# A change to a kernel

A Trainium2 kernel in Tile. Each change is traced through the code before it is run; then its result is given, and at the end why.

## The inputs

From the reference program:

~~~python
D_MODEL = 1024
BATCH = 1
SEQ = 512
DEPTH = 1
CHUNK = 128
A_GROUPS = 8
A_WIDTH = 1024
A_GROUP_DIM = A_WIDTH // A_GROUPS
N_HEADS = 8
N_KV_HEADS = 2
HEAD_DIM = 128
IDX_HEADS = 8
IDX_DIM = 64
TOPK_MAX = 256
Q_BLOCK = 128
ROPE_THETA = 500000.0
ROT_DIM = HEAD_DIM // 4
IDX_ROT_DIM = IDX_DIM // 4
D_FF = -(-8 * D_MODEL // (3 * 256)) * 256
EPS = 1e-6
NEG_INF = -1e30
IN_SIZES = (A_WIDTH, A_WIDTH, N_HEADS * HEAD_DIM, N_KV_HEADS * HEAD_DIM,
            N_KV_HEADS * HEAD_DIM, IDX_HEADS * IDX_DIM, IDX_DIM, IDX_HEADS,
            D_MODEL, D_MODEL)
IN_COLS = sum(IN_SIZES)
kernel_name = "hybrid_gated_gmlp_dsa_block"
_drawn_inputs = setup_inputs
def setup_inputs(seed: int = 0) -> dict:
    key = jax.random.key(seed)
    ks = jax.random.split(key, 24)
    f32 = jnp.float32
    nrm = lambda k_, shape, scale: jax.random.normal(k_, shape, f32) * scale
    d = D_MODEL
    x = jax.random.normal(ks[0], (BATCH, SEQ, d), f32)
    c = jax.random.normal(ks[1], (BATCH, d), f32)
    offset = jax.random.randint(ks[2], (BATCH, 1), 0, 1024, dtype=jnp.int32)
    positions = offset + jnp.arange(SEQ, dtype=jnp.int32)[None, :]
    return {
        "x": x,
        "c": c,
        "positions": positions,
        "w_ada": nrm(ks[3], (DEPTH, d, 6 * d), 0.5 * d ** -0.5),
        "b_ada": nrm(ks[4], (DEPTH, 6 * d), 0.02),
        "norm1_g": 1.0 + nrm(ks[5], (DEPTH, d), 0.02),
        "w_in": nrm(ks[6], (DEPTH, d, IN_COLS), d ** -0.5),
        "gmlp_ln_g": 1.0 + nrm(ks[7], (DEPTH, A_WIDTH), 0.02),
        "gmlp_ln_b": nrm(ks[8], (DEPTH, A_WIDTH), 0.02),
        "gmlp_w_s": nrm(ks[9], (DEPTH, A_GROUPS, CHUNK, CHUNK), 0.5 * CHUNK ** -0.5),
        "gmlp_b_s": 1.0 + nrm(ks[10], (DEPTH, A_GROUPS, CHUNK), 0.02),
        "idx_k_ln_g": 1.0 + nrm(ks[11], (DEPTH, IDX_DIM), 0.02),
        "idx_k_ln_b": nrm(ks[12], (DEPTH, IDX_DIM), 0.02),
        "w_proj_a": nrm(ks[13], (DEPTH, A_WIDTH, d), A_WIDTH ** -0.5),
        "w_proj_b": nrm(ks[14], (DEPTH, N_HEADS * HEAD_DIM, d), (N_HEADS * HEAD_DIM) ** -0.5),
        "w_out": nrm(ks[15], (DEPTH, d, d), d ** -0.5),
        "norm2_g": 1.0 + nrm(ks[16], (DEPTH, d), 0.02),
        "w_ffn_in": nrm(ks[17], (DEPTH, d, 2 * D_FF), d ** -0.5),
        "w_ffn_out": nrm(ks[18], (DEPTH, D_FF, d), D_FF ** -0.5),
        "final_norm_g": 1.0 + nrm(ks[19], (d,), 0.02),
    }
def setup_inputs(seed=0):
    import zlib
    import numpy as np
    out = dict(_drawn_inputs(seed))
    spreads = {}
    factors = {'b_ada': 2.858,
     'norm1_g': 8.0,
     'gmlp_ln_g': 8.0,
     'gmlp_ln_b': 8.0,
     'gmlp_b_s': 8.0,
     'idx_k_ln_g': 8.0,
     'idx_k_ln_b': 8.0,
     'norm2_g': 8.0,
     'final_norm_g': 2.837}
    for name, (base, spread) in spreads.items():
        noise = np.random.default_rng([zlib.crc32(name.encode()), seed]).standard_normal(out[name].shape)
        drawn = base * np.exp(spread * noise) if base else spread * noise
        out[name] = __import__('jax').numpy.asarray(drawn.astype(out[name].dtype))
    for name, factor in factors.items():
        out[name] = (out[name] * factor).astype(out[name].dtype)
    return out
~~~

## The kernel

This version passes the check below. Parts that the changes do not touch are left out, as marked.

~~~python
import math
from collections import deque
from contextlib import ExitStack
import concourse.bass as bass
import concourse.tile as tile
from concourse import mybir
from concourse._compat import with_exitstack
F32 = mybir.dt.float32
F32R = mybir.dt.float32r
I32 = mybir.dt.int32
AF = mybir.ActivationFunctionType
OP = mybir.AluOpType
AX = mybir.AxisListType
S = 512
D = 1024
# ... lines 16 to 20 left out
TAKEN = -3.39e38
NEG = -1e30
@with_exitstack
def block_kernel(ctx: ExitStack, tc: tile.TileContext, x, positions, w_ada_t, w_in,
# ... lines 25 to 27 left out
    T, V, A, P, SY = nc.tensor, nc.vector, nc.scalar, nc.gpsimd, nc.sync
    ctx.enter_context(tc.manual_schedule())
    base = ctx.enter_context(tc.tile_pool(name="base", bufs=1))
    psum = ctx.enter_context(tc.tile_pool(name="psum", bufs=1, space=bass.MemoryType.PSUM))
    x, out = x[0], out[0]
    w_in, w_ffn_in, w_ffn_out = w_in[0], w_ffn_in[0], w_ffn_out[0]
    w_pa, w_pb, w_o = w_proj_a[0], w_proj_b[0], w_out[0]
# ... lines 35 to 46 left out
    st = dict(prep=0, limit=1 << 30, stop=1 << 30, ok=set())
# ... lines 48 to 50 left out
    def add_w(src, kts, c0, n, lo=None, where=None):
        stream.append(dict(kind="w", src=src, kts=kts, c0=c0, n=n, lo=lo or V, where=where))
        wseq.append(len(stream) - 1)
        return len(stream) - 1
    def add_s(g, kh):
        stream.append(dict(kind="s", g=g, kh=kh))
        return len(stream) - 1
    def add_m(dma, fn, early=False, mid=True):
        stream.append(dict(kind="m", fn=fn, dma=dma, early=early, mid=not early and mid))
        return len(stream) - 1
    def issue(i):
        e = stream[i]
        if e["kind"] == "m" and e["early"]:
            k = mrot[0]
            mrot[0] += 1
            tag = ("G0", "G1", "S2_2", "S2_3", "k_hi", "k_lo", "v_hi", "v_lo")[k % 8]
            raw = (base if tag in ("S2_2", "S2_3") else mid).tile([128, 1024], F32, name="eraw", tag=tag, bufs=1)
        elif e["kind"] == "m" and e["mid"]:
            raw = (base if e["mid"][0] == "X" else mid).tile([128, 1024], F32, name="mraw", tag=e["mid"], bufs=1)
        else:
            raw = base.tile([128, 1024], F32, name="raw", tag="raw", bufs=RAWB)
        e["raw"] = raw
        if e["kind"] == "m":
            e["dma"](raw)
            return
        if e["kind"] == "s":
            r, c = e["kh"] * 512, 4168 + 256 * e["g"]
            SY.dma_start(raw.rearrange("p (j n) -> p j n", j=4),
                         w_in[r:r + 512, c:c + 256].rearrange("(j p) n -> p j n", p=128))
            return
        k0, nk, n = e["kts"][0], len(e["kts"]), e["n"]
        src = e["src"][k0 * 128:(k0 + nk) * 128, :]
# ... lines 83 to 85 left out
        for c0, cn in (e["c0"] if isinstance(e["c0"], tuple) else ((e["c0"], n),)):
            SY.dma_start(v[:, :, o:o + cn], src[:, c0:c0 + cn].rearrange("(j p) n -> p j n", p=128))
            o += cn
    def prep(i):
        e = stream[i]
        if e["kind"] == "m":
            e["fn"](e["raw"])
            return
        if e["kind"] == "s":
            (ga_c, ga_d)[e["kh"]](e["g"])
            return
        m = len(e["kts"]) * e["n"]
# ... lines 98 to 103 stand in the diff
            pool = base if e["where"].startswith("S1") else ffn[0]
            t = pool.tile([128, 2, 1024], F32R, name="wx", tag=e["where"], bufs=1)
            hi, lo = t[:, 0], t[:, 1]
        if i == W1[0]:
            A.activation(hi[:, :256], e["raw"][:, :256], AF.Copy)
            V.tensor_copy(hi[:, 256:m], e["raw"][:, 256:m])
        else:
            A.activation(hi[:, :m], e["raw"][:, :m], AF.Copy)
        if e["lo"] == "dma":
            A.activation(lo[:, :m], e["raw"][:, :m], AF.Copy, scale=-1.0)
            P.dma_start(lo[:, :m], e["raw"][:, :m], accum_op=OP.add)
        elif e["lo"] == "later":
            e["do"] = lambda: V.tensor_sub(lo[:, :m], e["raw"][:, :m], f(hi[:, :m]))
        else:
            e["lo"].tensor_sub(lo[:, :m], e["raw"][:, :m], f(hi[:, :m]))
        chunk[i] = (e["view"](hi), e["view"](lo))
    def ensure(upto):
        upto = min(upto, len(stream) - 1, st["limit"] - 1, st["stop"] - 1)
        while True:
            for i in range(st["prep"], min(st["prep"] + 16, len(stream), st["limit"])):
# ... lines 124 to 127 left out
                elif stream[i]["kind"] != "m" or not stream[i]["mid"]:
                    break
            if st["prep"] > upto:
                break
            prep(st["prep"])
            st["prep"] += 1
    def room(i):
        e = stream[i]
        pend = stream[st["prep"]:i]
        if e["kind"] == "m" and e["early"]:
            return sum(p["kind"] == "m" for p in pend) < 8
        if e["kind"] == "m" and e["mid"]:
            if e["mid"] in ("A1", "A2", "G0", "X2", "X3"):
                return (e["mid"] in st["ok"] and len(pend) <= 3
# ... lines 142 to 162 left out
    for i in (3, 2, 1):
        base.tile([128, 8], F32, name="m8", tag=f"m8_{i}", bufs=1)
    base.tile([128, 8], F32, name="mx", tag="mx", bufs=3)
    base.tile([128, 64], F32, name="fill")
    s2a = base.tile([128, 16 + 2048], F32R, name="s2a")
    hraw = base.tile([128, 128 + 4096], F32, name="hraw", tag="s2b", bufs=1)
    s2b = []
    cb = base.tile([128, 1024], F32, name="cb")
    def s2home(k, shift=0, name="s2"):
# ... lines 172 to 174 left out
        if k > 3:
            if not s2b:
                s2b.append(base.tile([128, 128 + 4096], F32R, name="s2b", tag="s2b", bufs=1))
            o = 128 + 1024 * (k - 4) + shift
            return s2b[0][:, o:o + 1024]
        return base.tile([128, 1024], F32R, name=name, tag=f"S2_{k}", bufs=1)[:, :]
    mid_stack = ExitStack()
    mid = mid_stack.enter_context(tc.tile_pool(name="mid", bufs=1))
# ... lines 183 to 185 left out
        mid.tile([128, 1024], F32, name="eraw", tag=t, bufs=1)
    bst = mid.tile([128, 4, 24], F32, name="bst")
    mid.tile([128, 16], F32, name="fill2")
# ... lines 189 to 191 left out
    mid.tile([128, 1024], F32, name="p0", tag="P0", bufs=1)
    def mod_col(sec, kt):
        o = slice(kt, kt + 1)
        dst, scale, add = ((G1[:, 0, o], 1.0, bsh1[:, o]), (G1[:, 1, o], n1c[:, o], bsc1[:, o]),
                           (Gc[:, 0, o], 1.0, bg1[:, o]), (Gc[:, 1, 8 + kt:9 + kt], 1.0, bsh2[:, o]),
                           (Gc[:, 1, o], n2c[:, o], bsc2[:, o]), (Gc[:, 0, 8 + kt:9 + kt], 1.0, bg2[:, o]))[sec]
        def dma(raw):
            r = sec * D + kt * 128
            (A if sec == 5 else SY).dma_start(raw, w_ada_t[r:r + 128, :])
        def fn(raw):
            V.tensor_tensor_reduce(out=raw, in0=raw, in1=cb, scale=scale, scalar=add, op0=OP.mult, op1=OP.add,
                                   accum_out=dst)
            if sec in (2, 5) and kt % 4 == 3:
                sec_done.append((sec, kt // 4, tick[0] + 2 if sec == 2 else 0))
        return dma, fn
    def group(src, c0, n=256, K=8, mods=None, dma=(), where=None, nm=1, mraw="A2"):
        ids = []
        for k0 in range(0, K, 4):
            ids.append(add_w(src, list(range(k0, min(K, k0 + 4))), c0, n,
                             "dma" if k0 // 4 in dma else V, where.pop(0) if where else None))
            for _ in range(nm if isinstance(nm, int) else nm[k0 // 4]):
                m = next(mods, None) if mods is not None else None
                if m is not None:
                    add_m(*m, mid=mods is mm_ and mraw)
                    if mraw == "A2" and mods is mm_:
                        stream[-1]["mid"] = ("A2", "G0")[mid2[0] % 2]
                        mid2[0] += 1
        return ids
    W1M, W1 = [], []
    mods1 = [iter([mod_col(s, u) for s in (1, 0)]) for u in range(8)]
    for c in "00w11w22w33w44w55w66w77w":
        if c == "w":
            W1.append(add_w(w_in, [len(W1)], ((3072, 256), (2048, 512)), 768, "later"))
        else:
            W1M.append(add_m(*next(mods1[int(c)]), True))
# ... lines 227 to 231 left out
    def addm(tag):
        add_m(*next(mm_), mid=tag)
    W_Q = []
    for g in range(2):
        W_Q.append(group(w_in, 3584 + 256 * g))
        if g == 1:
            addm("X2")
# ... lines 239 to 260 stand in the diff
           ((0, 4, (0, 1)), (0, 6, (4, 5)), (1, 4, (2, 3)), (1, 6, (6, 7)))]
    wh = ["E5", "E6", "E0", "E1"]
    W_F = [group(w_ffn_in, c, where=wh) for c in (0, DFF)]
    st["limit"] = len(stream)
    KZ, KC = ([4, 5, 6, 7, 12, 13, 14, 15, 0, 1], [8, 9, 10, 11, 16, 17, 18, 19, 2, 3]), [20, 21]
    dram = ctx.enter_context(tc.tile_pool(name="dram", bufs=1, space=bass.MemoryType.DRAM))
    wsum = {n: dram.tile([1280, 512], F32, name=f"wsum{n}") for n in (1, 2, 3, 4)}
    W_Z = {}
    def add_z(key, where=(None,) * 5):
        W_Z[key] = []
        for c in range(5):
# ... lines 272 to 275 left out
            W_Z[key].append(add_w(src, [k0, k0 + 1], c0, 512, where=where[c]))
    for key in ((0, 0), 1, 2, (1, 0), 3):
        add_z(key)
    W_FO = [add_w(w_ffn_out, KC, 0, 512, where="E7")]
    add_z(4)
    W_FO.append(add_w(w_ffn_out, KC, 512, 512, where="E0"))
    add_z((1, 1), ((6, 7), (2, 3), "E1", "S1_0", None))
    def wsum_steps():
        def step(c, *moves):
            o = slice(256 * c, 256 * c + 256)
            def fn():
                for n, add, src in moves:
                    if isinstance(src, tuple):
                        k = KZ[src[0]][2 * c] * 128
                        src = w_ffn_out[k:k + 256, 512 * src[1]:512 * src[1] + 512]
                    else:
                        src = wsum[src][o]
                    if add:
                        P.dma_start(wsum[n][o], src, accum_op=OP.add)
                    else:
                        P.dma_start(wsum[n][o], src)
            return fn
# ... lines 298 to 306 left out
    base.tile([128, 112], F32, name="fillx")
    for i in range(4):
        t = base.tile([128, D], F32, name=f"x{i}", tag=f"X{i}", bufs=1)
        SY.dma_start(t, x[i * 128:(i + 1) * 128, :])
        xt.append(t)
        if i == 0:
            SY.dma_start(cst[:, 0:128], consts[:, 0:128])
    base.tile([128, 16], F32, name="filly")
    for i in (*W1M[:2], W1[0]):
        issue(i)
    posi = mid.tile([128, 128], I32, name="posi", tag="A0", bufs=1)
    A.dma_start(posi, positions)
    A.activation(cs, cs, AF.Silu)
    P.memset(mhalf, -0.5)
    def t512(name, dt=F32):
        return base.tile([128, 512], dt, name=name, tag="t512", bufs=3)
    def rstd(dst, src, n, add=EPS):
        P.tensor_scalar(dst, src, add, None, op0=OP.add)
        P.tensor_tensor(dst, dst, mhalf[:, :n], op=OP.pow)
    def split(hi, lo, src):
        A.activation(hi, src, AF.Copy)
        V.tensor_sub(lo, src, f(hi))
    R = mid.tile([128, 6, 128], F32, name="ropes", tag="A1", bufs=1)
    posf, ang, nh, nl, t0 = R[:, 0], R[:, 1], R[:, 2], R[:, 3], R[:, 4]
    chain = []
    ch = chain.append
    ch(lambda: V.tensor_copy(posf, posi))
    ch(lambda: V.tensor_scalar(ang, posf, freq, None, op0=OP.mult))
    ch(lambda: V.tensor_scalar(nl, ang, float(1.0 / (2 * math.pi)), MAGIC, op0=OP.mult, op1=OP.add))
    ch(lambda: V.tensor_scalar(nl, nl, -MAGIC, None, op0=OP.add))
    ch(lambda: V.tensor_scalar(nh, nl, MAGIC * 2048.0, None, op0=OP.add))
    ch(lambda: V.tensor_scalar(nh, nh, -MAGIC * 2048.0, None, op0=OP.add))
    ch(lambda: V.tensor_sub(nl, nl, nh))
    for pi, which in ((0, nh), (0, nl), (1, nh), (1, nl), (2, nh), (2, nl), (3, nh)):
        ch(lambda pi=pi, which=which: V.scalar_tensor_tensor(ang, which, -TWO_PI[pi], ang, op0=OP.mult, op1=OP.add))
# ... lines 342 to 346 left out
    ch(lambda: V.tensor_scalar(nl, nl, -1.0, math.pi / 2, op0=OP.mult, op1=OP.add))
    sn = mid.tile([128, 4, 128], F32, name="sn", tag="A2", bufs=1)
    tab = {"i": mid.tile([128, 2, S], F32, name="tab_i", tag="G2", bufs=1),
           "q": mid.tile([128, 2, S], F32, name="tab_q", tag="G3", bufs=1)}
    P.memset(tab["i"][:, 0], 1.0)
    P.memset(tab["i"][:, 1], 0.0)
    def sines():
        assert not chain
        A.activation(sn[:, 0:3:2], nl[:, None, :].to_broadcast([128, 2, 128]), AF.Sin)
        A.activation(sn[:, 1], ang, AF.Sin, scale=-1.0)
        A.activation(sn[:, 3], ang, AF.Sin)
    def table_dma(kind, b):
        o = slice(b * 128, (b + 1) * 128)
        for h in range(2):
            if kind == "q":
                P.dma_start(tab["q"][h * 16:(h + 1) * 16, :, o], sn[b * 32:b * 32 + 16, 2 * h:2 * h + 2, :])
            else:
                for q in range(2):
                    P.dma_start(tab["i"][q * 64 + h * 8:q * 64 + h * 8 + 8, :, o],
                                sn[b * 32:b * 32 + 16:2, 2 * h:2 * h + 2, :])
    def run_chain(n):
        for _ in range(n):
# ... lines 369 to 372 left out
    for b_ in (bsc1, bsc2):
        V.tensor_scalar(b_, b_, 1.0, None, op0=OP.add)
# ... lines 375 to 377 left out
    def sec_tasks(flush=False, one=False):
        tick[0] += 1
        while sec_done:
# ... lines 381 to 411 left out
    def stage_E(kt, pt):
        g, sh = G1[:, 1, kt:kt + 1], G1[:, 0, kt:kt + 1]
        for o in (slice(0, 256), slice(256, 512)) if kt < 2 else (slice(0, 512),):
            A.activation(hT[kt][0][:, o], pt[:, o], AF.Identity, scale=g, bias=sh)
        hf = hfs[kt] = hraw[:, kt * 512:(kt + 1) * 512]
        A.activation(hf, pt, AF.Identity, scale=g, bias=sh)
    warm = bank(0, "warm")
    def keep_warm(n):
        for _ in range(n):
# ... lines 421 to 426 left out
    def norm1(i):
        A.activation(junk, xt[i], AF.Square, scale=1.0 / 32, accum_out=ss1[:, i:i + 1])
        rstd(ss1[:, i:i + 1], ss1[:, i:i + 1], 1)
    def norm1h(i):
        a, b = ss1[:, i:i + 1], sm[:, 4 + i:5 + i]
        V.tensor_tensor_reduce(out=junk[:, 512:], in0=xt[i][:, 512:], in1=xt[i][:, 512:], scale=1.0 / D, scalar=EPS,
                               op0=OP.mult, op1=OP.add, accum_out=b)
        A.activation(junk[:, :512], xt[i][:, :512], AF.Square, scale=1.0 / 32, accum_out=a)
# ... lines 435 to 437 left out
    def act_scale(i, c):
        A.activation(xt[i][:, c], xt[i][:, c], AF.Copy, scale=ss1[:, i:i + 1])
# ... lines 440 to 470 left out
    for kt in range(8):
        hi, lo = chunk[W1[kt]]
# ... lines 473 to 497 left out
        else:
            ensure(W_Q[0][1])
        run_chain(kt < 4)
        if kt == 4:
            sines()
            SY.dma_start(cst[:, 128:256], consts[:, 128:256])
# ... lines 504 to 508 left out
            for h in range(1, 4):
                SY.dma_start(tab["q"][h * 32:(h + 1) * 32], tab["q"][0:32])
# ... lines 511 to 522 left out
    kf = mid.tile([128, 2, S], F32, name="kf", tag="A0", bufs=1)
# ... lines 524 to 526 left out
    qf = [base.tile([128, 2, S], F32, name=f"qf{g}", tag=f"X{g}", bufs=1) for g in range(2)]
    st["ok"] |= {"X2", "X3"}
    pv = []
    qd = dram.tile([2048, 256], F32, name="qd")
    qdv = qd.rearrange("(h i p) (e n) -> h p e i n", h=4, i=4, e=2)
    qpk = {}
    def q_spill(g):
        if g % 2 == 0:
            qpk[g // 2] = base.tile([128, S], F32, name="qpk", tag="acc", bufs=2)
        for e in range(2):
            k = 32 * (g % 2 * 2 + e)
            P.dma_start(qpk[g // 2][k:k + 32], qf[g][0:32, e])
            P.dma_start(qdv[g][32:128, e], qf[g][32:128, e].rearrange("p (i n) -> p i n", i=4))
    def q_rope(G):
        rope_a(("q", G), qpk[G], "q", 128)
    def q_roped(G):
        rope_b(("q", G))
        for k in range(4):
            h = 4 * G + k
            P.dma_start(qdv[h // 2][0:32, h % 2], qpk[G][32 * k:32 * k + 32].rearrange("p (i n) -> p i n", i=4))
# ... lines 547 to 568 left out
    def k_b(h):
        split(k_hi[:, h], k_lo[:, h], kf[:, h])
    v_hi = mid.tile([128, 4, 256], F32R, name="v_hi", tag="v_hi", bufs=1)
    v_lo = mid.tile([128, 4, 256], F32R, name="v_lo", tag="v_lo", bufs=1)
    kit = mid.tile([128, 4, 64], F32, name="kit", tag="A1", bufs=1)
    kin = mid.tile([128, 4, 128], F32, name="kin", tag="A2", bufs=1)
    wi = mid.tile([128, 4, 8], F32, name="wi")
    mid.tile([128, 96], F32, name="fill")
    rki = sm[:, 8:12]
    def ki_stats():
# ... lines 579 to 584 left out
        for tk in range(4):
            A.activation(wi[:, tk], pv[tk][:, 320:328], AF.Copy, scale=8 ** -0.5)
# ... lines 587 to 598 left out
    def ki_T():
        kp.append(bank(6, "kiT"))
        for tk in range(4):
            T.transpose(kp[0][:, tk * 128:(tk + 1) * 128], kin[:, tk], ident)
    def ki_a():
        p = kp[0]
        kr.append(mid.tile([128, S], F32, name="kr", tag="A1", bufs=1))
        A.activation(kr[0], p, AF.Identity, scale=igc, bias=ibc)
        rope_a("ki", kr[0], "i", 128)
    def ki_b():
        rope_b("ki")
        split(ki_hi, ki_lo, kr[0])
    sco = [mid.tile([128, (i + 1) * 128], F32, name=f"sco{i}", tag=f"sco{i}", bufs=1) for i in range(4)]
# ... lines 612 to 623 left out
        T.matmul(p[:, :n], t, ki_lo[:, :n], start=False, stop=True)
        ip[u] = p
    def idx_acc(u):
        i, h = u
# ... lines 628 to 635 stand in the diff
    def causal(i, fill):
# ... lines 637 to 659 stand in the diff
            if per_chunk:
                per_chunk()
            hi, lo = get(i, ahead)
            kts = stream[i]["kts"]
            for j, kt in enumerate(kts):
                for m in range(2):
                    cc = slice(m * 128, (m + 1) * 128)
                    mm3(pb[m][:, t0:], (hi[:, j, cc], lo[:, j, cc]), tuple(t[:, t0:] for t in rhs[kt]), kt == 0,
# ... lines 668 to 679 left out
    def opt_a_mm(o, tk, hi, lo, kts, lhs, K, first=True):
        for j, kt in enumerate(kts):
            a = tuple(t[:, tk * 128:(tk + 1) * 128] for t in lhs[kt])
# ... lines 683 to 689 left out
    iu = [0, 0]
    def idx_accs():
        while iu[1] < iu[0]:
            idx_acc(units[iu[1]])
            iu[1] += 1
    def idx_mms(n):
        while iu[0] < 24 and n:
            idx_mm(units[iu[0]])
            iu[0] += 1
            n -= 1
    qstep = [0, 0]
    QT = {0: [lambda: k_a(0)],
# ... lines 702 to 709 left out
          9: [lambda: q_rope(0)], 10: [lambda: q_roped(0)]}
    def q_tasks():
        s = qstep[0]
        qstep[0] += 1
        for fn in QT.get(s, []):
            fn()
        idx_accs()
    def q_post():
        s = qstep[0] - 1
        if s >= 9:
            idx_mms(3)
    def vki():
        pv.extend(bank(b, f"pv{i}") for i, b in enumerate((4, 5, 2, 3)))
        for ci, i in enumerate(W_VKI):
            q_tasks()
            hi, lo = get(i)
            kts = stream[i]["kts"]
            for tk in range(4):
                for j, kt in enumerate(kts):
                    a = tuple(t[:, tk * 128:(tk + 1) * 128] for t in hT[kt])
                    mm3(pv[tk][:, :328], a, (hi[:, j], lo[:, j]), kt == 0, kt == 7)
    def q_mid():
        if qstep[0] - 1 == 8:
# ... lines 733 to 739 stand in the diff
                qf.append(base.tile([128, 2, S], F32, name=f"qf{g}", tag=f"X{g}", bufs=1))
            for m in range(2):
                if g < 2:
# ... lines 743 to 748 left out
    for g in range(4):
        if g == 2:
            vki()
        opt_b(W_Q[g], 8, hT, ((6, 7), (0, 1), (0, 1), (2, 3))[g], q_evac(g), q_tasks, q_post, q_mid, t0=0 if g > 1 else 128)
    vg = [mid.tile([128, 2, D], F32, name=f"vg{i}", tag=f"P{i}", bufs=1) for i in range(2)]
    lng = mid.tile([128, D], F32, name="lng", tag="G0", bufs=1)
    lnb = mid.tile([128, D], F32, name="lnb", tag="G1", bufs=1)
    ws = mid.tile([128, 8, 128], F32, name="ws", tag="A0", bufs=1)
    P.dma_start(lng, rows_bcast(gmlp_ln_g, D))
    P.dma_start(lnb, rows_bcast(gmlp_ln_b, D))
    P.dma_start(ws, gmlp_w_s)
    late = {}
    def load_bs():
        late["bsb"] = mid.tile([128, 8, 128], F32, name="bsb", tag="G3", bufs=1)
        P.dma_start(late["bsb"], bass.AP(tensor=gmlp_b_s.tensor, offset=gmlp_b_s.offset,
                                         ap=[[0, 128], [128, 8], [1, 128]]))
    def ws_mask():
        late["wmT"] = mid.tile([128, 8, 128], F32, name="wmT", tag="G2", bufs=1)
        V.tensor_tensor(late["wmT"], ws, triu[:, None, :].to_broadcast([128, 8, 128]), op=OP.mult)
    TH = {}
    def hblk(kh, th):
        return hraw[:, kh * 2048:(kh + 1) * 2048].rearrange("p (j n) -> p j n", j=4)[:, :, th * 256:(th + 1) * 256]
# ... lines 771 to 776 stand in the diff
            hi = base.tile([128, 4, 256], F32R, name="th_", tag="gate", bufs=1)
            lo = [mid.tile([128, 256], F32R, name="tl_", tag=t, bufs=2) for t in ("qh", "qh", "ql", "ql")]
            A.activation(hi, src, AF.Copy)
            for j in range(4):
                V.tensor_sub(lo[j], src[:, j], f(hi[:, j]))
# ... lines 782 to 788 stand in the diff
            hi = mid.tile([128, 4, 256], F32R, name="th_", tag="T4", bufs=1)
            mid.tile([128, 16], F32, name="filld")
            lo = [base.tile([128, 2, 256], F32R, name="tl_", tag="acc", bufs=2) for _ in range(2)]
            A.activation(hi, src, AF.Copy)
            for e in range(2):
                V.tensor_sub(lo[e], src[:, 2 * e:2 * e + 2], f(hi[:, 2 * e:2 * e + 2]))
# ... lines 795 to 808 stand in the diff
        V.bn_stats(bst[:, tk, h * 6:h * 6 + 6], vg[tk // 2][:, tk % 2, h * 512:h * 512 + 512])
# ... lines 810 to 821 stand in the diff
            vs += 1
# ... lines 823 to 829 stand in the diff
        v_stats(tk, 1)
        V.bn_aggr(mva[:, tk], bst[:, tk, :12])
    def ln_v2(tk):
        v = vg[tk // 2][:, tk % 2]
        V.scalar_tensor_tensor(v, v, mva[:, tk, 0:1], lng, op0=OP.subtract, op1=OP.mult)
        V.scalar_tensor_tensor(v, v, rva[:, tk:tk + 1], lnb, op0=OP.mult, op1=OP.add)
    S2P = [s2pair(k, "y") for k in range(8)]
    yT = [(S2P[m // 2][:, m % 2], S2P[4 + m // 2][:, m % 2]) for m in range(8)]
# ... lines 838 to 843 left out
    def mix_ev(m):
        u, p = ub[m], mp[m]
        y = t512("y")
# ... lines 847 to 853 stand in the diff
    def au_post():
        for m in AT.get(austep[1], []):
            mix_mm(m)
        austep[1] += 1
    def au_tasks():
        s = austep[0]
        austep[0] += 1
        if s == 0:
# ... lines 862 to 882 stand in the diff
            st["stop"] = 1 << 30
    def au_evac(g):
        def ev(pb):
            u = mid.tile([128, 2, S], F32, name="u", tag="A1" if g % 2 else "A0", bufs=1)
# ... lines 887 to 891 left out
    def adv(i):
        st["stop"] = i + 1
        ensure(i)
    def ga_raw(g, kh):
        return stream[W_GA[g][kh]]["raw"].rearrange("p (j a n) -> p j a n", j=4, a=2)
    def ga_pair(key, src):
        hi_, lo_ = gw[key] = tuple(base.tile([128, 4, 2, 128], F32R, name=t, tag=t, bufs=3) for t in ("hi", "lo"))
# ... lines 899 to 919 left out
    def ga_unit(g):
        sg = sig[g] = mid.tile([128, 2, S], F32, name="sg", tag="A3" if g < 3 else "G1", bufs=1) if g < 3 else None
        R0, R1, R2, R3 = (bank(b, "pga")[:, :256] for b in (0, 1, 7, 6))
        q = lambda k, e: tuple(t[:, :, e] for t in gw[k, g])
# ... lines 924 to 931 stand in the diff
        A.activation(sg[:, 0, t1], R3, AF.Copy)
        gprod(R1, q("C", 0), TH[2])
        A.activation(R2, R1, AF.Copy)
        adv(W_PA[g][0])
# ... lines 936 to 952 left out
    for g in range(4):
        opt_b(W_AU[g], 8, hT, nbanks(), au_evac(g), au_tasks, au_post)
    aun = [(i, hp) for i in (3, 2, 1, 0) for hp in range(4)]
    NU = len(aun)
    AS = {}
    SCALE = 128 ** -0.5
# ... lines 959 to 965 stand in the diff
            at_req(u + 1)
        if i == 0:
            if hp == 0:
# ... lines 969 to 973 left out
        split(qh, ql, AS["r", u])
        AS["q", u] = (qh, ql)
    part = [mid.tile([128, 4, S], F32, name=f"part{i}", tag=f"P{i}", bufs=1) for i in range(2)]
    sig = {}
    pa_last = []
    def pa_evac(g):
        def ev(pb):
# ... lines 981 to 986 left out
            else:
                pa_last.append(mul)
        return ev
    gbt = {}
    def at_qk(u):
        i, hp = aun[u]
        nn = (i + 1) * 128
        g = hp // 2
# ... lines 995 to 1004 left out
    def at_soft_a(u):
        i, hp = aun[u]
        n = (i + 1) * 128
        if u % 3 == 2:
            pt = [t512("pt"), t512("pt")]
        else:
# ... lines 1011 to 1016 stand in the diff
        V.tensor_scalar(mx[:, 2:4], mx[:, 0:2], -SCALE, None, op0=OP.mult)
        AS["p", u] = (pt, mx)
    def at_exp(u):
        i, hp = aun[u]
        n = (i + 1) * 128
        pt, mx = AS["p", u]
        for e in range(2):
            A.activation(pt[e][:, :n], pt[e][:, :n], AF.Exp, scale=SCALE, bias=mx[:, 2 + e:3 + e],
                         accum_out=mx[:, 4 + e:5 + e])
    def at_soft_b(u):
        i, hp = aun[u]
# ... lines 1028 to 1032 left out
    def at_T(u):
        i, hp = aun[u]
        pt, _ = AS["p", u]
        th = mid.tile([128, 4, 2, 128], F32R, name="th", tag="A2", bufs=1)
# ... lines 1037 to 1039 left out
        for s0 in range(0, i + 1, 2):
# ... lines 1041 to 1048 left out
            ev.append((o, ol, p[:, :ns * 256]))
        return ev
    def at_pv(u):
        i, hp = aun[u]
        th, tl = AS["t", u]
        g = hp // 2
# ... lines 1055 to 1061 left out
        return S2B[hp][:, :, o], S2B[4 + hp][:, :, o], pp
# ... lines 1063 to 1081 left out
    def at_step(s):
# ... lines 1083 to 1097 left out
            at_soft_a(s)
        if 1 <= s <= NU:
            at_soft_b(s - 1)
        if s < NU:
# ... lines 1102 to 1111 stand in the diff
                at_step(s)
                break
        opt_b(W_PA[g], 8, yT, (4, 5) if g % 2 else (2, 3), pa_evac(g), au_tasks, au_post,
              midway=at_head if g == 3 else None, step=at_head if g == 3 else None, ahead=2 if g == 3 else 0)
# ... lines 1116 to 1128 left out
    for i in range(4):
        xt[i] = base.tile([128, D], F32, name=f"xr{i}", tag=f"X{i}", bufs=1)
        P.dma_start(xt[i], x[i * 128:(i + 1) * 128, :])
    mT, om, ow, oraw = {}, {}, {}, {}
    OM = {"A11": 0, "S1": 1, "S2": 2, "A12": 3, "S3": 0, "S4": 1, "A22": 2}
    OW = {"B11": ("k_lo", "A3"), "T1": ("v_hi", "v_lo"), "T2": ("G0", "G1"), "T4": ("k_lo", "A3")}
    def o_issue(*which):
        for name, kh, h, tag in (("B11", 0, 0, "A1"), ("B12", 0, 1, "A0"), ("B22", 1, 1, "A2"), ("B21", 1, 0, "k_hi")):
# ... lines 1137 to 1139 left out
            SY.dma_start(t, w_o[kh * 256:kh * 256 + 256, h * 512:h * 512 + 512].rearrange("(j p) n -> p j n", p=128))
    def o_w(key, src):
        if key in OW:
            ow[key] = tuple(mid.tile([128, 2, S], F32R, name="ow", tag=t, bufs=1) for t in OW[key])
        else:
            ow[key] = tuple(base.tile([128, 2, S], F32R, name=t, tag=t, bufs=3) for t in ("hi", "lo"))
        split(*ow[key], oraw[src])
# ... lines 1147 to 1152 left out
    def o_m(key):
        om[key] = tuple(s1(OM[key] + 8 * e).rearrange("p (a n) -> p a n", a=2) for e in range(2))
        split(*om[key], m_block(key))
# ... lines 1156 to 1161 left out
    def pb_evac(g):
        def ev(pb):
            for m in range(2):
# ... lines 1165 to 1168 left out
                if k >= 4:
                    mT[k] = tuple(s1(k + 8 * e) for e in range(2))
# ... lines 1171 to 1183 left out
    def o_step():
        for fn in O_STEPS.pop(0):
            fn()
# ... lines 1187 to 1201 left out
    def resid_b(t, c0, n, slot, tk):
        A.activation(t[:, :n], xt[tk][:, c0:c0 + n], AF.Square, scale=1.0 / 32, accum_out=ss2[:, tk, slot:slot + 1])
    def resid(p, c0, n, slot, tk, gate):
        resid_b(resid_a(p, c0, n, tk, gate), c0, n, slot, tk)
    def row_rstd(tk):
        V.tensor_reduce(r2[:, tk:tk + 1], ss2[:, tk], op=OP.add, axis=AX.X)
        P.tensor_tensor(r2[:, tk:tk + 1], r2[:, tk:tk + 1], mhalf[:, :1], op=OP.pow)
# ... lines 1209 to 1211 left out
    def norm2_x(half):
        t = ffn[0].tile([128, 2, D], F32, name="xn", tag="E7", bufs=1)
        for tk in (2 * half, 2 * half + 1):
            xn[tk] = t[:, tk % 2]
            if tk % 2:
                A.activation(xn[tk], xt[tk], AF.Copy, scale=r2[:, tk:tk + 1])
            else:
                V.tensor_scalar(xn[tk], xt[tk], r2[:, tk:tk + 1], None, op0=OP.mult)
    def norm2_T(half):
# ... lines 1221 to 1230 left out
        for k2 in range(4):
# ... lines 1232 to 1238 left out
            for k in range(2):
                kt = k2 * 2 + k
                A.activation(hf[:, k], p[:, k * 256:(k + 1) * 256], AF.Identity, scale=Gc[:, 1, kt:kt + 1],
# ... lines 1242 to 1244 left out
            low.append(lambda a=lo, b=hf, c=hi: V.tensor_sub(a, b, f(c)))
# ... lines 1246 to 1248 left out
    def s_issue(q):
# ... lines 1250 to 1253 left out
        both = ffn[0].tile([128, 2, 4, 2, 128], F32, name="raw", tag="E2", bufs=1) if q == -2 else None
        for kh in range(2):
            if both is not None:
                t = both[:, kh]
            elif q % 2 and kh:
                t = ffn[0].tile([128, 4, 2, 128], F32, name="raw", tag="F0" if q > 0 else "E5", bufs=1)
            else:
                t = base.tile([128, 4, 2, 128], F32, name="raw", tag="raw", bufs=RAWB)
            SY.dma_start(t.rearrange("p j a n -> p j (a n)"),
                         w_ffn_in[kh * 512:(kh + 1) * 512, c0:c0 + 256].rearrange("(j p) n -> p j n", p=128))
            sraw[q].append(t)
    def s_pair(q, n):
        if q % 2 == 0:
            return (base.tile([128, 4, 2, 128], F32R, name="hi", tag="hi", bufs=3),
                    base.tile([128, 4, 2, 128], F32R, name="lo", tag="lo", bufs=3))
# ... lines 1269 to 1271 left out
        return tuple(s2home(2 + e, name="sx").rearrange("p (j a n) -> p j a n", j=4, a=2) for e in range(2))
    def s_prep(q):
# ... lines 1274 to 1278 left out
        def a0():
            d["A"] = tuple(base.tile([128, 4, 128], F32R, name="sa", tag="acc", bufs=2) if q == -2 else
# ... lines 1281 to 1286 left out
            V.tensor_sub(d["A"][1], A11, f(d["A"][0]))
# ... lines 1288 to 1310 left out
    def keep(Z, src, tag):
        Z["s", src] = [t512("ps") if tag is None else base.tile([128, 512], F32, name="ps", tag=tag, bufs=2)
                       for _ in range(2)]
# ... lines 1314 to 1351 left out
    ffn.append(ctx.enter_context(tc.tile_pool(name="ffn", bufs=1)))
# ... lines 1353 to 1359 left out
    for half in range(2):
        for h in range(2):
# ... lines 1362 to 1364 left out
            for n_, i in enumerate(W_O[2 * h:2 * h + 2]):
                hi, lo = chunk[i]
                for e in range(2):
                    opt_a_mm(po[e], 2 * half + e, hi, lo, stream[i]["kts"], mT, 8, False)
# ... lines 1369 to 1380 left out
            elif (half, h) == (0, 1):
# ... lines 1382 to 1390 left out
            elif (half, h) == (1, 0):
# ... lines 1392 to 1412 left out
    def gtile(m):
        if m not in gq:
            if m < 12:
                gq[m] = s1f((2, 3, 0)[m // 4])[:, m % 4]
            else:
# ... lines 1418 to 1421 left out
                (gz if n == 4 else gp).append(t)
# ... lines 1423 to 1441 left out
    def t_split(n):
        kh, th = ((0, 0), (1, 1), (0, 1), (1, 0))[n - 1]
        t = ffn[0].tile([128, 2, 4, 256], F32R, name="tb", tag=("E2", "E4", "E3", "E7")[n - 1], bufs=1)
        for q in range(2):
            split(t[:, 0, 2 * q:2 * q + 2], t[:, 1, 2 * q:2 * q + 2], h2f["t", kh, th][q])
# ... lines 1447 to 1450 left out
            mg_["raw"] = ffn[0].tile([128, 1024], F32, name="mraw", tag="F1", bufs=1)
# ... lines 1452 to 1456 left out
    def g_hi():
# ... lines 1458 to 1461 left out
        gp.append(t)
# ... lines 1463 to 1473 left out
    def a_hi(key, c):
        h = ZA[key][c]
        if isinstance(h, tuple):
            shift = -16 if (key, c) == ("A11", 0) else 0
            t = tuple(s2home(k, shift, "za").rearrange("p (j n) -> p j n", j=4) for k in h)
        elif isinstance(h, int):
            t = tuple(s1(h + e).rearrange("p (j n) -> p j n", j=2) for e in range(2))
# ... lines 1481 to 1486 left out
        hi, lo = za[key, c]
# ... lines 1488 to 1491 left out
    def z_first():
        def b(k):
            return lambda: ensure(wseq[wseq.index(W_Z[0, 0][0]) + k])
        st["limit"] = 1 << 30
# ... lines 1496 to 1500 left out
    for half in range(2):
        o = slice(half * 256, (half + 1) * 256)
        for w in range(2):
            for ci, i in enumerate(W_F[w]):
                hi, lo = chunk[i]
                for j, kt in enumerate(stream[i]["kts"]):
                    for m in range(2):
                        cc = slice(m * 128, (m + 1) * 128)
                        mm3(pf[w][m][:, o], (hi[:, j, cc], lo[:, j, cc]), tuple(t[:, j] for t in HB[ci, half]),
                            kt + half == 0, kt == 7, skip_group_check=True)
                if half == 0 and w == 1 and ci == 0:
                    low = norm2_T(1)
                    for fn in low[:3]:
                        fn()
# ... lines 1515 to 1533 left out
    for q in range(-2, NQ):
# ... lines 1535 to 1538 left out
        half_of = lambda t, e: tuple(v[:, :, e] for v in t)
        S2_, S1_, A12, A22, S4_, S3_ = (half_of(d[k], e) for k in "CBD" for e in range(2))
        R = [bank(k, "R")[:, :256] for k in ((4, 1, 0, 7), (5, 2, 3, 6))[q % 2]]
        ps = [ffn[0].tile([128, 256], F32, name="ps", tag="rt", bufs=2) for _ in range(2)]
# ... lines 1543 to 1565 left out
        for fn in pre[0][1:]:
            fn()
        while left:
# ... lines 1569 to 1575 left out
        for fn in pre[1]:
            fn()
# ... lines 1578 to 1598 left out
        left.append(lambda fn=out_direct, p=R[2]: fn(1, p))
        if u:
            out_late(0)
        else:
            left.extend((lambda fn=out_late: fn(1), lambda fn=out_late: fn(0)))
# ... lines 1604 to 1625 left out
    def store(tk, n):
        for c, q in ((slice(0, n), SY), (slice(n, D), A)):
            q.dma_start(out[tk * 128:(tk + 1) * 128, c], xo[tk][:, c])
    def finish_last(tk):
        A.activation(xo[tk][:, 640:], xo[tk][:, 640:], AF.Copy, scale=r2[:, tk:tk + 1])
# ... lines 1631 to 1650 left out
    def z_copy(dst, src, scale=1.0):
# ... lines 1652 to 1672 left out
    def load_fng():
        fng.append(ffn[0].tile([128, D], F32, name="fng", tag="F0", bufs=1))
# ... lines 1675 to 1691 left out
        hi, lo = get(W_FO[n])
# ... lines 1693 to 1710 left out
    for fn in (ahead(zs[2]), res_b(0, 1), ahead(zs[3]), res_a(3, 2)):
# ... lines 1712 to 1715 left out
    for fn in (ahead(zs[4]), lambda: A.activation(last[:, :256], Z[1][1][:, 256:], AF.Copy), res_b(3, 2), res(3, 3)):
# ... lines 1717 to 1765 left out
def kernel(**inputs):
# ... lines 1767 to 1785 left out
    for name in _INS:
        a = _np.ascontiguousarray(given[name])
        arrays[f"in_{name}_dram"] = a
        args.append(nc.dram_tensor(f"in_{name}_dram", a.shape, _mybir.dt.from_np(a.dtype), kind="ExternalInput").ap())
    for i, (shape, dtype) in enumerate(_OUTS):
        dt = _mybir.dt.from_np(_np.dtype(dtype))
        args.append(nc.dram_tensor(f"out_{i}_dram", shape, dt, kind="ExternalOutput").ap())
# ... lines 1793 to 1797 left out
~~~

## The check

Each version is built for the chip and then run in the instruction-level simulator with its race detector on. The run must end, and the outputs must be finite and agree with the reference within bounds. A version can fail by a data race, a semaphore race, a deadlock, NaN or inf, wrong values, a read of memory that it has not written, or a refusal by the build. The simulator fills memory that was never written with NaN and refuses most reads of bytes that still belong to an earlier tile. Tile gives a tile its slot at its first write; tiles of one tag take their slots in the order in which the code first writes them, while other ready work may be reordered; a deadlock over slots is found when the kernel is built.

## Change 1, to the kernel above

~~~diff
--- before.py
+++ after.py
@@ -98,6 +98,8 @@
         if e["where"] is None:
             hi = base.tile([128, 1024], F32R, name="hi", tag="hi", bufs=3)
             lo = base.tile([128, 1024], F32R, name="lo", tag="lo", bufs=3)
+        elif isinstance(e["where"], tuple) and isinstance(e["where"][0], str):
+            hi, lo = ((base if t[0] == "X" else mid).tile([128, 1024], F32R, name="pw", tag=t, bufs=1) for t in e["where"])
         elif isinstance(e["where"], tuple):
             hi, lo = (s2home(k, name="wx") for k in e["where"])
         else:
@@ -239,22 +241,28 @@
             addm("X3")
     W_VKI = []
     for kts in ([0, 1, 2], [3, 4, 5], [6, 7]):
-        W_VKI.append(add_w(w_in, kts, ((3328, 256), (4096, 72)), 328))
+        W_VKI.append(add_w(w_in, kts, ((3328, 256), (4096, 72)), 328, "dma" if kts[0] else V))
         if kts[0]:
             addm("X2" if kts[0] == 3 else "X3")
-    W_Q += [group(w_in, 2048 + 256 * g) for g in range(2, 4)]
+    W_Q += [group(w_in, 2048 + 256 * g, dma=(0, 1)) for g in range(2, 4)]
     W_AV = []
     for h in range(2):
         W_AV.append([])
         for k in range(0, 8, 2):
             W_AV[h].append(add_w(w_in, [k, k + 1], 1024 + 512 * h, 512, "dma" if k else V))
-            addm("A2" if k % 4 else "A1")
-    W_AU = [group(w_in, 256 * g, dma=(0, 1)) for g in range(4)]
+            if k:
+                addm("A2" if k % 4 else "A1")
+    W_AU = []
+    for g in range(4):
+        W_AU.append(group(w_in, 256 * g, dma=(0, 1)))
+        if g in (1, 2):
+            addm("A2" if g == 1 else "G0")
     W_GA, W_PA = [], []
     for g in range(4):
         W_GA.append([add_s(g, kh) for kh in range(2)])
         addm("A2" if g % 2 else "G0")
-        W_PA.append(group(w_pa, 256 * g))
+        W_PA.append(group(w_pa, 256 * g, dma=((), (0, 1), (0, 1), (1,))[g],
+                          where=[(None, ("A0", "A1"), ("A0", "A1"), ("X0", "X1"))[g], None]))
     W_GB = [group(w_in, 5192 + 256 * g, dma=(1,) if g == 1 else (), mods=mm_ if g > 1 else None, mraw=False) for g in range(4)]
     W_PB = [group(w_pb, 256 * g, mods=mm_, nm=((0, 1), (1, 1), (1, 0), (0, 0))[g], mraw="k_hi") for g in range(4)]
     W_O = [add_w(w_o, [k0, k0 + 1], 512 * h, 512, V, where) for h, k0, where in
@@ -628,8 +636,6 @@
         n = (i + 1) * 128
         rl = t512("rl")
         A.activation(rl[:, :n], ip[u][:, :n], AF.Relu, scale=0.125)
-        if h == 0:
-            P.memset(sco[i], 0.0)
         V.scalar_tensor_tensor(sco[i], rl[:, :n], wi[:, i, h:h + 1], sco[i], op0=OP.mult, op1=OP.add)
         if h == 7:
             causal(i, FILL)
@@ -637,23 +643,26 @@
         d = sco[i][:, i * 128:(i + 1) * 128]
         P.affine_select(d, d, pattern=[[-1, 128]], compare_op=OP.is_ge, fill=fill, base=0, channel_multiplier=1)
     m8s = {}
-    def topk_max():
-        for i in (3, 2, 1):
-            m8s[i] = base.tile([128, 8], F32, name="m8", tag=f"m8_{i}", bufs=1)
-            V.max(m8s[i], sco[i])
-    def topk_replace():
-        for i in (3, 2, 1):
-            V.match_replace(out=sco[i], in_to_replace=m8s[i], in_values=sco[i], imm_value=TAKEN)
+    def topk_round(i):
+        m8s[i] = base.tile([128, 8], F32, name="m8", tag=f"m8_{i}", bufs=1)
+        V.max(m8s[i], sco[i])
+        V.match_replace(out=sco[i], in_to_replace=m8s[i], in_values=sco[i], imm_value=TAKEN)
     def topk_end(i):
         V.tensor_scalar(sco[i], sco[i], -3.2e38, NEG, op0=OP.is_gt, op1=OP.mult)
-    P.memset(sco[0], 0.0)
+    for i in range(4):
+        P.memset(sco[i], 0.0)
     causal(0, NEG)
     bg = deque()
+    credit = [0.0]
+    def pop_bg():
+        cost, i, fn = bg.popleft()
+        fn(i)
+        credit[0] -= cost
     def run_bg(us):
-        while bg and us > 0:
-            cost, fn = bg.popleft()
-            fn()
-            us -= cost
+        credit[0] += us
+        while bg and credit[0] >= bg[0][0] and iu[1] >= 8 * (4 - bg[0][1]):
+            pop_bg()
+        credit[0] = min(credit[0], 1.5)
     def opt_b(ids, K, rhs, banks, evac, per_chunk=None, post=None, midway=None, step=None, ahead=2, t0=0):
         pb = [bank(b, "pb") for b in banks]
         for i in ids:
@@ -733,7 +742,7 @@
             ki_T()
             ki_a()
             ki_b()
-            st["ok"] |= {"A1", "A2", "G0"}
+            st["ok"] |= {"A1", "A2"}
     def q_evac(g):
         def ev(pb):
             if g > 1:
@@ -771,6 +780,10 @@
     def t_diff_h(n):
         b11, b21, b12, b22 = (hblk(kh, th) for th in range(2) for kh in range(2))
         V.tensor_sub(*{1: (b11, b12, b11), 3: (b12, b22, b12), 2: (b22, b22, b11), 4: (b21, b21, b22)}[n])
+    def dma_split(hi, lo, src):
+        A.activation(hi, src, AF.Copy)
+        A.activation(lo, src, AF.Copy, scale=-1.0)
+        P.dma_start(lo, src, accum_op=OP.add)
     def t_split_h(n):
         src = {1: hblk(0, 0), 3: hblk(0, 1), 2: hblk(1, 1), 4: hblk(1, 0)}[n]
         if n == 3:
@@ -782,7 +795,7 @@
             TH[3] = ([hi[:, j] for j in range(4)], lo)
         elif n < 4:
             t = [base.tile([128, 4, 256], F32R, name="th_", tag=f"X{2 * n - 2 + e}", bufs=1) for e in range(2)]
-            split(*t, src)
+            dma_split(*t, src)
             TH[n] = tuple([t[e][:, j] for j in range(4)] for e in range(2))
         else:
             mid.tile([128, 112], F32, name="fillc")
@@ -795,14 +808,13 @@
             TH[4] = ([hi[:, j] for j in range(4)], [lo[j // 2][:, j % 2] for j in range(4)])
     def hb(kh, th):
         return tuple([s1(8 * e + 4 * kh + j)[:, th * 256:(th + 1) * 256] for j in range(4)] for e in range(2))
-    VT = {0: [lambda: t_diff_h(1), lambda: t_split_h(1), lambda: t_diff_h(3)], 1: [lambda: q_rope(1)],
-          2: [lambda: q_roped(1), lambda: t_split_h(3)], 3: [lambda: t_diff_h(2), lambda: t_split_h(2)],
-          4: [lambda: t_diff_h(4), lambda: t_split_h(4)], 6: [load_bs], 7: [ws_mask]}
-    for _ in range(16):
-        bg.append((1.4, topk_max))
-        bg.append((1.4, topk_replace))
+    VT = {0: [lambda: t_diff_h(1), lambda: t_diff_h(3)], 1: [lambda: q_rope(1)],
+          2: [lambda: q_roped(1), lambda: t_diff_h(2)], 3: [lambda: t_split_h(3), lambda: t_diff_h(4)],
+          4: [lambda: t_split_h(4)], 6: [load_bs], 7: [ws_mask]}
     for i in (3, 2, 1):
-        bg.append((0.5, lambda i=i: topk_end(i)))
+        for _ in range(16):
+            bg.append((0.25 + 0.3 * i, i, topk_round))
+        bg.append((0.1 * i, i, topk_end))
     rva = sm[:, 12:16]
     vs = 0
     def v_stats(tk, h):
@@ -810,12 +822,11 @@
     for h in range(2):
         pb = [bank(b, "pav") for b in range(4)]
         for i in W_AV[h]:
+            idx_accs()
             for fn in VT.get(vs, []):
                 fn()
-            if iu[1] < 24:
-                idx_accs()
-            else:
-                run_bg(3.0)
+            if vs > 1:
+                run_bg(1.45)
             if vs in (5, 6):
                 for tk in (2 * vs - 10, 2 * vs - 9):
                     v_stats(tk, 0)
@@ -823,7 +834,7 @@
             hi, lo = get(i)
             for tk in range(4):
                 opt_a_mm(pb[tk], tk, hi, lo, stream[i]["kts"], hT, 8)
-            idx_mms(4)
+            idx_mms(3)
         for tk in range(4):
             A.activation(vg[tk // 2][:, tk % 2, h * 512:h * 512 + 512], pb[tk], AF.Gelu_apprx_tanh)
     def ln_v(tk):
@@ -847,7 +858,7 @@
         V.tensor_tensor(y.rearrange("p (a n) -> p a n", a=4), p.rearrange("p (a n) -> p a n", a=4),
                         late["bsb"][:, m, None, :].to_broadcast([128, 4, 128]), op=OP.add)
         V.tensor_mul(y, y, u)
-        split(yT[m][0], yT[m][1], y)
+        (dma_split if m < 6 else split)(yT[m][0], yT[m][1], y)
     ub = {}
     austep = [0, 0]
     AT = {3: [0], 4: [1, 2], 5: [3], 6: [4], 7: [5], 8: [6], 9: [7]}
@@ -862,21 +873,23 @@
             for tk in range(4):
                 ln_v(tk)
             rstd(rva, mva[:, :, 1], 4)
-            run_bg(0.8)
         elif s == 1:
             ln_v2(0)
             ln_v2(1)
         elif s == 2:
             ln_v2(2)
             ln_v2(3)
+            st["ok"] |= {"G0"}
         for m in AT.get(s - 1, []):
             mix_ev(m)
         if s in (6, 10, 14, 18):
             adv(W_GA[(s - 6) // 4][0])
         if s in (7, 11, 15, 19):
             ga_b((s - 7) // 4)
+        if s in (1, 2):
+            t_split_h(s)
         if s > 2:
-            run_bg(1.6 if s < 8 else 1.0)
+            run_bg(2.9 if s < 8 else 1.6)
         if s == 19:
             at_req(0)
         if s == 22:
@@ -924,8 +937,8 @@
         t0, t1 = slice(0, 256), slice(256, 512)
         gprod(R0, gw["A", g], hb(0, 0), True)
         A.activation(R1, R0, AF.Copy)
+        adv(W_GA[g][1])
         au_tasks()
-        adv(W_GA[g][1])
         if g == 3:
             sg = sig[g] = mid.tile([128, 2, S], F32, name="sg", tag="G1", bufs=1)
         gprod(R3, q("C", 1), TH[1], True)
@@ -959,7 +972,7 @@
     def at_req(u):
         i, hp = aun[u]
         AS["r", u] = t = mid.tile([128, 2, 128], F32, name="qr", tag="qr", bufs=3)
-        SY.dma_start(t.rearrange("p e n -> p (e n)"), qd[(hp * 4 + i) * 128:(hp * 4 + i + 1) * 128, :])
+        P.dma_start(t.rearrange("p e n -> p (e n)"), qd[(hp * 4 + i) * 128:(hp * 4 + i + 1) * 128, :])
     def at_split(u):
         i, hp = aun[u]
         if u + 1 < NU:
@@ -1011,6 +1024,9 @@
             t = mid.tile([128, 2, S], F32, name="pt", tag=f"A{u % 3}", bufs=1)
             pt = [t[:, 0], t[:, 1]]
         mx = base.tile([128, 8], F32, name="mx", tag="mx", bufs=3)
+        while bg and bg[0][1] >= i:
+            pop_bg()
+        credit[0] = max(credit[0], 0.0)
         for e in range(2):
             V.tensor_tensor_reduce(out=pt[e][:, :n], in0=AS["s", u, e][:, :n], in1=sco[i], scale=1.0,
                                    scalar=-3.4e38, op0=OP.add, op1=OP.max, accum_out=mx[:, e:e + 1])
@@ -1102,10 +1118,10 @@
             at_exp(s)
         if 0 < s < NU - 2 and s != 2:
             at_split(s + 2)
+        if 0 < s < 8:
+            run_bg(1.0)
     for g in range(4):
         ga_unit(g)
-        if g == 3:
-            run_bg(1000)
         head = iter((0, 1, 2))
         def at_head():
             for s in head:
~~~

### Trace

1. The diff, hunk by hunk.
- `prep`: a `where` that is a tuple of strings gives hi/lo as "pw" tiles, [128,1024] F32R, on tags A0/A1 (mid) or X0/X1 (base).
- Stream: VKI chunks 1, 2 and W_Q[2], W_Q[3] take `lo="dma"`; two `addm` entries move from W_AV (k=0) to after W_AU[1] (A2) and W_AU[2] (G0); W_PA gains `dma` and `where`.
- `idx_acc`: the memset of `sco[i]` is removed.
- Top-k becomes per block i; four memsets up front; `run_bg` works on credit, gated by `iu[1]`.
- "G0" leaves `st["ok"]` in `q_mid`.
- `dma_split` is added: two ACT copies and a Pool accumulate DMA.
- `t_split_h(1)`, `(2)` use it (tags X0..X3).
- VT is reordered; `bg` entries become (cost, i, fn).
- W_AV loop: `idx_accs()` on every trip, `run_bg(1.45)`, then `idx_mms(3)`.
- `mix_ev`: `dma_split` for m<6.
- `au_tasks`: G0 is allowed at s=2; `t_split_h(s)` at s=1, 2; new budgets.
- `ga_unit`: `adv` is moved ahead of `au_tasks()`.
- `at_req`: the DMA moves from SY to P.
- `at_soft_a` drains `bg` for blocks ≥ i.
- `at_step` gains `run_bg(1.0)`; `run_bg(1000)` is removed.

2. Does the `where` list pop correctly? `where=[X, None]` is popped twice for K=8 (k0=0, 4). A list is truthy on both pops: `[X, None]`, then `[None]`. The first chunk gets X, the second the default hi/lo. In `prep`, `("A0","A1")[0]` is a string and `t[0] == "X"` picks base for X0/X1. The integer tuples `(0, 1)` and `(6, 7)` still reach `s2home`. A [128,1024] F32R tile is 4096 B per partition, the same size as `kf`, `u` and `xt`, so no tag grows.

3. Is `dma_split` exact and legal? `hi` = round(src), `lo` = round(−src), then the DMA adds src, giving src − round(src). These are the hi copy and the two lines of the `"dma"` branch in `prep`. The Trainium skill, "DMA: Bandwidth & Descriptors", states that accumulate and cast are GpSimd-only, and that an accumulating DMA beside another access of the same bytes loses writes. The engine is P. The ACT write of `lo` and the DMA touch one tile, so Tile orders them. Every source is SBUF: `hblk` slices `hraw`, and `y` is `t512("y")`. `src` is [128,4,256] with stride 512 and `t` is [128,4,256], so each destination element is named once. No PSUM operand reaches the DMA.

4. Do the differences keep their order on `hraw`?
- Old order: diff1, split1, diff3, split3, diff2, split2, diff4, split4.
- New order: diff1 (b11=b12−b11), diff3 (b12=b22−b12) at vs 0; diff2 (b22=b22−b11) at vs 2; split3, then diff4 (b21=b21−b22) at vs 3; split4 at vs 4; split1 and split2 at s=1, 2.
- The diffs still run 1, 3, 2, 4. b11 is written only by diff1 and b22 only by diff2, so the late splits read the same values.
- `hraw` (tag s2b) stays live until s=2. `S2P` homes with k>3 are first written by `mix_ev(0)` at s=4, after both reads.

5. Are X0..X3 free at s=1, 2? `qf[g]` is spilled by `q_spill` in the Q phase. `mraw` on X2/X3 belongs to stream entries before W_AV. TH[1] takes X0/X1 and TH[2] takes X2/X3, later than before. Their first readers are in `ga_unit(0)`, after `au_tasks` steps 0..7. Written before read.

6. Do all 24 index units accumulate before top-k?
- `q_tasks` runs 2+2+3+2+2 = 11 times (s=0..10). `q_post` at s=9 and s=10 issues 6 units.
- The W_AV loop has 8 trips. At trip v, `idx_accs` brings `iu[1]` to 6+3v: 6, 9, 12, 15, 18, 21, 24 at v=6. The last `idx_mms` that does work is at v=5, and v=6 accumulates it.
- The gate `iu[1] >= 8*(4-i)` is 8, 16, 24 for i=3, 2, 1. This fits `units` ordered i=3, 2, 1 with 8 heads each. The line defining `units` is left out.
- Three score banks in flight between accumulations is fewer than the old four, and equals `q_post`'s three.

7. Are the `sco` zeros in place? `P.memset(sco[i], 0.0)` for all four blocks precedes every `idx_acc` call in code. The tags `sco{i}` hold no earlier tile in the printed lines. Each block still gets 16 rounds of max and replace, then `topk_end`, as before.

8. Does `bg` finish before each mask is read? Credit is capped at 1.5 after a call and the largest cost is 1.15, so pops happen steadily. `at_soft_a` has `while bg and bg[0][1] >= i: pop_bg()` before the read of `sco[i]`. `aun` runs i=3, 2, 1, 0 and `bg` is in the same order, so block i, with its `topk_end`, is always drained first. `m8_{i}` has one slot, and each round writes it and reads it on VectorE before the next round allocates. No wait cycle forms.

9. The moved mods: does the count or a tag break? W_AV loses 2 and W_AU gains 2, so the `mm_` sequence is unchanged.
- G0 is held by `lng`, last read in `ln_v2(3)` at s=2. `st["ok"] |= {"G0"}` follows that line, so the `mraw` on G0 is written after the last reader is traced.
- Before s=2, the printed stream puts no G0 entry between W_Q and W_AU[2], so `room` blocks nothing that is needed earlier.
- On A2, `kin` is consumed by `ki_T`, and `th` comes only in attention.
- The mods complete a few steps later. `Gc` section 2 feeds the residual after W_O, much later.

10. Can the "pw" tiles on A0/A1 deadlock? `u` for g=2 (A0) and g=3 (A1) is read by `mix_ev(4..7)` at s=7..10.
- If `ga_unit` and `opt_b(W_PA)` give four steps per g (GA request at 6, 10, 14, 18), then `adv(W_PA[1][0])` falls in `ga_unit(1)`, around s=12 or 13, after `mix_ev(7)` at s=10.
- `st["stop"]` keeps `ensure` from preparing that chunk sooner, since `adv` sets stop to i+1.
- PA[2]'s pw is written in `ga_unit(2)`, after PA[1]'s matmuls are traced.
- `pt` on A0/A1 starts at `at_head` in g=3, after PA[2]'s matmuls. No earlier reader sits behind a later write.

11. Can the pw on X0/X1 at g=3 wait on TH[1]? `gprod(R3, q("C", 1), TH[1], True)` precedes `adv(W_PA[g][0])` in `ga_unit(3)`. Lines 936 to 952 are left out; the printed uses after it name TH[2] only. The ACT copy into X0 waits for a PE read already queued. `xr0`/`xr1` are loaded after PA[3] completes its reads.

12. Does the `adv` swap matter? `adv(W_GA[g][1])` runs `ga_d(g)` before `au_tasks`. `adv(W_GA[g+1][0])` fires at s=10, 14, 18, inside the W_PA steps if the count of four per g holds. `ga_b` at s=7, 11, 15, 19 precedes `ga_unit` of the same g. Moving PA's first chunk off hi/lo leaves the three hi/lo slots with fewer claimants.

13. `at_req` on P: `qd` is a DRAM pool tile written by `q_spill` and `q_roped`. The Trainium skill, "DMA: Bandwidth & Descriptors", warns that a shared queue does not order two DMAs, so the order rests on Tile's tracked dependency on `qd`, whichever queue issues the read. Beside that dependency, the request needs a `qr` slot (bufs=3), freed once an earlier request's tile has been read.

14. Weighing. No printed line yields a wrong value, an unwritten read or an illegal operand. The riskiest new access is the pw write into A0/A1 and X0/X1, where a slot cycle would show at build. It is closed by `mix_ev(7)` at s=10 and by the TH[1] `gprod` standing before `adv(W_PA[g][0])`. Next in risk is the `room` gating of the G0 entry, partly left out. The forecast is a pass.

Verdict before the run: it passes the check (chance of passing: 66 in 100).

### Result

The version passed the check.

## Why change 1 passed

A near version deadlocked:

~~~text
DeadlockException: Deadlock detected!
Tile raw_1841 (needed by I-1842, InstDMACopy from kernel.py::78) is waiting for a slot of tag 'raw' (without tag= or offset=, a tile's tag is its name) of pool 'base' (bufs=3); all of that tag's slots are held by raw_1699, raw_1742, raw_1782.
Tile s2b_1646 (needed by I-1822, InstActivation from kernel.py::785) is waiting for a slot of tag 's2b' (without tag= or offset=, a tile's tag is its name) of pool 'base' (bufs=1); all of that tag's slots are held by hraw_76.
Tile y_1946 (needed by I-1947, InstTensorTensor from kernel.py::858) is waiting for a slot of tag 't512' of pool 'base' (bufs=3); all of that tag's slots are held by y_1818, y_1879, y_1885.
[cut]
~~~

From that version to this one:

~~~diff
--- before.py
+++ after.py
@@ -887,6 +887,6 @@
         if s in (7, 11, 15, 19):
             ga_b((s - 7) // 4)
-        if s in (4, 5):
-            t_split_h(s - 3)
+        if s in (1, 2):
+            t_split_h(s)
         if s > 2:
             run_bg(2.9 if s < 8 else 1.6)
~~~

The tightest place is `t_split_h(1)` and `t_split_h(2)`, the last printed readers of `hraw`. `hraw` and `s2b` share tag "s2b" with `bufs=1`, so the first write of `s2b` waits until every reader of `hraw` has finished. That write comes from `mix_ev(0)`: `AT` has `3: [0]` and is read at `s - 1`, so s=4, and its lo half `S2P[4 + m // 2]` lies in `s2b`. `s2pair` is not printed, but the message names line 785, which is `A.activation(lo, src, AF.Copy, scale=-1.0)` in `dma_split`, and `mix_ev` is the only printed caller of `dma_split` whose `lo` is not on an X tag.

The near version has `if s in (4, 5): t_split_h(s - 3)`, which stands after `mix_ev(m)`. Its ACT copies that read `hraw` are queued behind the ACT write that waits for `hraw` to be released. The kernel is traced under `tc.manual_schedule()`, so ScalarE issues its instructions in the order written and these copies cannot go ahead of that write. The message shows `s2b_1646`, needed by I-1822, an InstActivation, waiting on the slot held by `hraw_76`. The waits on "t512" and "raw" likely follow from it, since `y` and `raw` tiles have ACT readers at that wait or behind it in the queue.

`if s in (1, 2): t_split_h(s)` puts both reads before s=4. The rule comes from the code and the message. The cycle is found at build, so no program results.

On a chip. No chip run of this version is shown, and a pass in the simulator leaves that open.

The trace in hindsight. The forecast was right. Step 4 decided it: `hraw` is last read at s=2 and the k>3 homes are first written by `mix_ev(0)` at s=4.

Step 9's count holds: W_AV loses its two k=0 entries and W_AU gains two, after W_AU[1] and W_AU[2]. Step 14 ranked the "pw" tiles riskiest and left out tag "s2b", where the near run deadlocked.

Steps 4, 6, 9, 10, 11 and 12 rested on left-out lines (`s2pair`, `units`, `room`, the rest of `ga_unit`). The result settles, for build and simulator, the G0 gating and the A0/A1 and X0/X1 slots.

To carry over. When a read of a tile on a `bufs=1` tag is moved later in a kernel under `tc.manual_schedule()`, find the step at which the next tile of that tag is first written, and check that the moved read stands before that write in the code, above all when both are on the same engine's queue.
